# A change to a kernel

A Trainium2 kernel in raw Bass. Each change is traced through the code before it is run; then its result is given, and at the end why.

## The inputs

From the reference program:

~~~python
D_MODEL = 1024
BATCH = 1
SEQ = 512
DEPTH = 2
DEC_BATCH = 8
DEC_SEQ = 1
PAST_LEN = 2048
PAGE_SIZE = 128
N_A = DEPTH // 2
N_B = DEPTH - N_A
PLE_DIM = 256
EPS = 1e-6
GLA_HEADS = 4
GLA_DK = D_MODEL // 2
GLA_DV = D_MODEL
GLA_HK = GLA_DK // GLA_HEADS
GLA_HV = GLA_DV // GLA_HEADS
GATE_RANK = 16
GATE_NORM = 16.0
CHUNK = 64
GLA_IN = 2 * GLA_DK + 2 * GLA_DV + GATE_RANK
SB_HEADS = 16
SB_HD = D_MODEL // SB_HEADS
SB_WIDTH = SB_HEADS * SB_HD
Q_BLOCK = 128
SB_BIAS_INIT = -8.0
kernel_name = 'yoco_gla_stickbreaking_step'
_drawn_inputs = setup_inputs
def setup_inputs(seed: int = 0) -> dict:
    key = jax.random.key(seed)
    ks = jax.random.split(key, 24)
    n_pages = PAST_LEN // PAGE_SIZE
    n_pool = (DEC_BATCH * n_pages * 5) // 4
    def nrm(k, shape, scale=1.0):
        return jax.random.normal(k, shape, jnp.float32) * scale
    perm = jax.random.permutation(ks[5], n_pool)[:DEC_BATCH * n_pages]
    page_table = perm.reshape(DEC_BATCH, n_pages).astype(jnp.int32)
    return {
        'x_prompt': nrm(ks[0], (BATCH, SEQ, D_MODEL)),
        'x_sample': nrm(ks[1], (DEC_BATCH, DEC_SEQ, D_MODEL)),
        'state_gla': nrm(ks[2], (N_A, DEC_BATCH, GLA_HEADS, GLA_HK, GLA_HV), 0.3),
        'cache_k': nrm(ks[3], (n_pool, PAGE_SIZE, SB_HEADS, SB_HD)),
        'cache_v': nrm(ks[4], (n_pool, PAGE_SIZE, SB_HEADS, SB_HD)),
        'page_table': page_table,
        'p_prompt': nrm(ks[6], (DEPTH, BATCH, SEQ, PLE_DIM)),
        'p_sample': nrm(ks[7], (DEPTH, DEC_BATCH, DEC_SEQ, PLE_DIM)),
        'g_pre': 1.0 + nrm(ks[8], (DEPTH, D_MODEL), 0.05),
        'w_ple_gate': nrm(ks[9], (DEPTH, D_MODEL, D_MODEL), D_MODEL ** -0.5),
        'w_ple_up': nrm(ks[10], (DEPTH, PLE_DIM, D_MODEL), 0.5 * PLE_DIM ** -0.5),
        'g_ple': 1.0 + nrm(ks[11], (DEPTH, D_MODEL), 0.05),
        'gla_w_in': nrm(ks[12], (N_A, D_MODEL, GLA_IN), D_MODEL ** -0.5),
        'gla_w_gk2': nrm(ks[13], (N_A, GATE_RANK, GLA_DK), GATE_RANK ** -0.5),
        'gla_b_gk': nrm(ks[14], (N_A, GLA_DK), 0.1),
        'gla_g_out': 1.0 + nrm(ks[15], (N_A, GLA_HV), 0.05),
        'gla_w_out': nrm(ks[16], (N_A, GLA_DV, D_MODEL), 0.5 * GLA_DV ** -0.5),
        'g_kv': 1.0 + nrm(ks[17], (D_MODEL,), 0.05),
        'w_kv': nrm(ks[18], (D_MODEL, 2 * SB_WIDTH), D_MODEL ** -0.5),
        'sb_w_in': nrm(ks[19], (N_B, D_MODEL, 2 * SB_WIDTH), D_MODEL ** -0.5),
        'sb_bias': SB_BIAS_INIT + nrm(ks[22], (N_B, SB_HEADS), 0.3),
        'sb_w_out': nrm(ks[20], (N_B, SB_WIDTH, D_MODEL), 0.5 * SB_WIDTH ** -0.5),
        'g_final': 1.0 + nrm(ks[21], (D_MODEL,), 0.05),
    }
def setup_inputs(seed=0):
    import zlib
    import numpy as np
    out = dict(_drawn_inputs(seed))
    spreads = {}
    factors = {'cache_k': 8.0,
     'cache_v': 7.744,
     'g_ple': 8.0,
     'gla_g_out': 4.168,
     'sb_w_in': 8.0,
     'sb_bias': 8.0,
     'sb_w_out': 7.562}
    for name, (base, spread) in spreads.items():
        noise = np.random.default_rng([zlib.crc32(name.encode()), seed]).standard_normal(out[name].shape)
        drawn = base * np.exp(spread * noise) if base else spread * noise
        out[name] = __import__('jax').numpy.asarray(drawn.astype(out[name].dtype))
    for name, factor in factors.items():
        out[name] = (out[name] * factor).astype(out[name].dtype)
    return out
~~~

## The kernel

This version passes the check below. Parts that the changes do not touch are left out, as marked.

~~~python
import concourse.bass as bass
from concourse import mybir
from contextlib import ExitStack
F32 = mybir.dt.float32
F32R = mybir.dt.float32r
BF16 = mybir.dt.bfloat16
I32 = mybir.dt.int32
ALU = mybir.AluOpType
ACT = mybir.ActivationFunctionType
AX = mybir.AxisListType
P = 128
D = 1024
KT = D // P
NP_TOK = 512
NS = 8
T = NP_TOK + NS
H2 = T // 2
TB = NP_TOK // P
# ... lines 19 to 25 left out
SH, HD = 16, 64
NPG = 16
# ... lines 28 to 53 left out
NSB = len(S_BLOCKS)
# ... lines 55 to 64 left out
assert _n == NPAGES
FEW = PAGES_THROUGH[PHASES["up0"][0] - 1]
SLOT_OF = [i % 8 if i < S_WIDE else (i - S_WIDE) % 4 for i in range(NSB)]
# ... lines 68 to 73 left out
QUAD = 4
PAIR_BUF, PAIR_TURN = {}, {}
for _p in range(1, NJOBS // 2):
# ... lines 77 to 79 left out
    PAIR_TURN[_p] = sum(b == PAIR_BUF[_p] for b in PAIR_BUF.values())
ZW = NPG * P + SH
ZBANKS = ((1, 256, (1,)), (0, 512, (0, 2)), (2, 512, (3,)))
ZB = {0: (0, 0), 2: (0, P), 1: (1, 0), 3: (2, 0)}
PSEG = {0: 0, 2: 128, 1: 512, 3: 768}
SEG = {0: 0, 2: 129, 1: 514, 3: 771}
NZ = P * (1 + 2 + 3 + 4)
AB = {0: (3, 0), 1: (4, 0), 3: (4, 384), 2: (1, 256)}
AO = {0: 0, 1: 512, 3: 896, 2: 1024}
# ... lines 89 to 115 left out
QUADS = NPAGES // QUAD
PER_SAMPLE = NPG // QUAD
class Steps:
    def __init__(self, engine, sem):
        self.engine, self.sem, self.n = engine, sem, 0
# ... lines 121 to 128 left out
def build(nc, x_prompt, x_sample, state_gla, cache_k, cache_v, page_table, p_prompt, p_sample,
# ... lines 130 to 132 left out
    with ExitStack() as ctx:
        top = [(nc.sbuf_base + 63) // 64 * 64]
        def at(name, shape, dt, offset):
            return nc.alloc_sbuf_tensor_at(name, shape, dt, offset=offset)
        def size(shape, dt=F32):
            n = 2 if dt == BF16 else 4
            for s in shape[1:]:
                n *= s
            return (n + 63) // 64 * 64
        def new(name, shape, dt=F32):
            t = at(name, shape, dt, top[0])
            top[0] += size(shape, dt)
            assert top[0] <= nc.sbuf_usable_end, (name, top[0] - nc.sbuf_usable_end)
            return t
        hT = new("hT", [P, KT, T])
# ... lines 148 to 153 left out
        work = new("work", [P, 4, T])
        sqacc = new("sqacc", [P, T])
        rstd = new("rstd", [P, T])
# ... lines 157 to 171 left out
        ssq, srt, srstd = new("ssq", [P, 4]), new("srt", [P, 4]), new("srstd", [P, 4])
        off_ring = top[0]
        slot = [new(f"slot{i}", [P, D]) for i in range(4)]
        off_zq = top[0]
        zs = new("zs", [P, ZW])
        zall = at("zall", [P, NPG, P], F32, off_zq)
        qb = new("qb", [P, 2, D])
        offA = top[0]
        xa_hi, xa_lo = new("xa_hi", [P, KT, T], F32R), new("xa_lo", [P, KT, T], F32R)
        off_phase = top[0]
        top[0] = off_zq
        xs = new("xs", [P, HV])
        hsA, hsB = new("hsA", [P, SV, P]), new("hsB", [P, SV, P])
        qkS = new("qkS", [P, HV])
        vS = new("vS", [P, HV])
        qmask = new("qmask", [P, GH, NS, SW])
        gS, ogS, sgS, upS = (new(n, [P, HV]) for n in ("gS", "ogS", "sgS", "upS"))
        psS = new("psS", [SW, PLE])
        pTs = new("pTs", [P, 2, SW])
        fold = new("fold", [P, P])
        m8 = new("m8", [P, NS])
        mb = new("mb", [P, NS, SW])
        lrS = new("lrS", [SW, RANK])
        lrT = new("lrT", [RANK, SW])
        assert top[0] <= offA, top[0] - offA
        kmask = work[:, 2:4, :].rearrange("p a b -> p (a b)")[:, 0:NS * P].rearrange("p (b n) -> p b n", b=NS)
        top[0] = off_phase
        offB = off_phase
        qT = new("qT", [P, GH, NP_TOK])
        kT = new("kT", [P, GH, NP_TOK])
        gkT = new("gkT", [P, GH, NP_TOK])
        off_s0 = top[0]
        vtok = new("vtok", [P, TB, D])
        dec = new("dec", [P, GH, NCH])
        top[0] = off_s0 + size([P, TB, D]) + size([P, P])
        gT = new("gT", [P, KT, NP_TOK])
        off_small = top[0]
        chmask = new("chmask", [P, NP_TOK])
        attmask = new("attmask", [P, P])
        w2 = new("w2", [RANK, GH * HK])
        off_gla = top[0]
        kdtok = new("kdtok", [P, 2, TB, P])
        attT = new("attT", [P, 2, NP_TOK])
        off_states = top[0]
        states = new("states", [P, NCH, HV])
        gE, gD = ([at(f"{n}{i}", [P, NP_TOK], F32, off_states + (2 * i + e) * size([P, NP_TOK])) for i in range(2)]
                  for e, n in enumerate(("gE", "gD")))
        end_gla = top[0]
        xin = at("xin", [P, TB, D], F32, off_phase)
        vrows = at("vrows", [NVEC, P], F32, off_s0)
        s0 = at("s0", [P, NS * GH, HV], F32, off_s0)
        assert off_s0 + size([P, NS * GH, HV]) <= off_small
        up0T = [at(f"up0T{i}", [P, 4, NP_TOK], F32, o) for i, o in enumerate((off_phase + 2 * size([P, KT, T]), off_small))]
        oP = offA + size([P, KT, T])
        pin0 = at("pin0", [P, TB, PLE], F32, oP)
        pT_hi, pT_lo = (at(n, [P, 2, NP_TOK], F32R, oP + size([P, TB, PLE]) + i * size([P, 2, NP_TOK]))
                        for i, n in enumerate(("pT_hi", "pT_lo")))
        xn = {1: at("xn1", [P, KT, T], F32, offB), 2: at("xn2", [P, KT, T], F32, offA), 3: at("xn3", [P, KT, T], F32, oP)}
        xb_hi, xb_lo = (at(n, [P, KT, T], F32R, offB + i * size([P, KT, T])) for i, n in enumerate(("xb_hi", "xb_lo")))
        top[0] = offA
        q1T = new("q1T", [P, KT, NP_TOK])
        K1T = new("K1T", [P, KT, T])
        assert top[0] <= off_phase
        top[0] = offB + 2 * size([P, KT, T])
        g1T = new("g1T", [P, KT, T])
        off_V1 = top[0]
        V1 = new("V1", [P, TB, D])
        assert end_gla <= nc.sbuf_usable_end
        off_slots = nc.sbuf_usable_end // 64 * 64 - 4 * D * 4
        assert off_slots >= off_gla and off_slots + D * 4 >= top[0]
        slot += [at(f"slot{4 + i}", [P, D], F32, off_slots + (1 + i) % 4 * D * 4) for i in range(4)]
        up1T = at("up1T", [P, KT, T], F32, off_V1)
        pT1_hi, pT1_lo = (at(n, [P, 2, T], F32R, oP + i * size([P, 2, T])) for i, n in enumerate(("pT1_hi", "pT1_lo")))
        pin1 = at("pin1", [P, TB, PLE], F32, offA)
        ps1 = at("ps1", [NS, PLE], F32, offA + size([P, TB, PLE]))
        ystage = at("ystage", [P, TB, D], F32, offB)
        ysrow = at("ysrow", [NS, D], F32, offB + size([P, TB, D]))
        bmask, ob = qb[:, 0, :], qb[:, 1, :]
        ssig = at("ssig", [P, PAST], F32, off_zq + size([P, ZW]))
        scum = at("scum", [P, PAST + 1], F32, off_V1)
# ... lines 252 to 258 stand in the diff
        sA = {name: bank[b][:, 0:HV] for name, b in S_BANK.items()}
        sB, sC = bank[3], bank[2]
        def chunk_bank(c):
            return bank[6 + c % 2][:, (c // 2 % 2) * HV:(c // 2 % 2 + 1) * HV]
        sems = {}
        def S(name):
            if name not in sems:
                sems[name] = ctx.enter_context(nc.semaphore(name))
            return sems[name]
        block = ctx.enter_context(nc.Block())
        def weight_pair_source(p):
            name = phase_of(2 * p)
            o = (2 * p - PHASES[name][0]) * P
            w, c0 = {"q": (gla_w_in[0], 0), "k": (gla_w_in[0], 512), "v": (gla_w_in[0], 1024),
                     "g": (gla_w_in[0], 2048), "wo0": (gla_w_out[0], 0), "ple0": (w_ple_gate[0], 0),
                     "q1": (sb_w_in[0], 0), "g1": (sb_w_in[0], D), "K": (w_kv, 0), "V": (w_kv, D),
                     "wo1": (sb_w_out[0], 0), "ple1": (w_ple_gate[1], 0)}[name]
            return w.rearrange("(k p) n -> p k n", p=P)[:, :, c0 + o:c0 + o + 2 * P]
        def raw_pair(p):
            name = phase_of(2 * p)
            return w_raw[:, p % 2, :].rearrange("p (k n) -> p k n", k=2 if name[:2] == "up" else KT)
        def whole_view(j):
            return w_unsplit[PAIR_BUF[j // 2]].rearrange("p (k n) -> p k n", k=KT)[:, :, P * (j % 2):P * (j % 2 + 1)]
        def pair_buffer(p):
            return w_unsplit[PAIR_BUF[p]].rearrange("p (k n) -> p k n", k=KT)
        def split_views(j):
            k = 2 if phase_of(j)[:2] == "up" else KT
            n = 1024 // k
            return (raw_pair(j // 2)[:, :, n * (j % 2):n * (j % 2) + n],
                    w_hi[j % 2][:].rearrange("p (k n) -> p k n", k=k),
                    w_lo[j % 2][:].rearrange("p (k n) -> p k n", k=k))
        def tokens_of(x_set):
            return T if x_set >= 3 else NP_TOK
        def x_parts(n):
            hi, lo = (xa_hi, xa_lo) if X_SETS[n // KT] == "A" else (xb_hi, xb_lo)
            t = tokens_of(n // KT)
            return hi[:, n % KT, 0:t], lo[:, n % KT, 0:t]
        def x_order(n):
            return X_SPLIT.index(n // KT) * KT + n % KT
        def x_whole(n):
            return xn[n // KT][:, n % KT, 0:tokens_of(n // KT)]
        def x_gain(n):
            g0 = X_GAIN[n // KT]
            if g0 is None:
                return None
            c = g0 + (n % 2 if g0 == GOUT else n % KT)
            return gcol[:, c:c + 1]
        def last_tile(name):
            j0, n, _ = PHASES[name]
            return tiles_through(j0 + n - 1)
        def halves(ap):
            return ap.rearrange("p (t n) -> p t n", t=2)
        def by_feature(ap):
            return ap.rearrange("p (v g t) -> p v g t", v=SV, g=GH)
        assert max(map(query_job, range(NS))) < PHASES["g1"][0]
        @block.sync
        def _(sp):
            for r0, n, v in ((0, 16, g_pre), (16, 16, g_ple), (32, 8, g_kv), (GFINAL, 8, g_final),
                             (GOUT, 2, gla_g_out), (BGK, 4, gla_b_gk)):
                flat = v if len(v.shape) == 1 else v.rearrange("a b -> (a b)")
                sp.dma_start(vrows[r0:r0 + n, :], flat.rearrange("(r c) -> r c", c=P)).then_inc(S("vec_in"), 16)
            sp.dma_start(biasrow[0:1, 0:SH], sb_bias).then_inc(S("bias_in"), 16)
            sp.wait_ge(S("s_zero"), 2)
            for g in range(GH):
                sp.dma_start(xs[SW * g:SW * g + NS, :], x_sample[:, 0, g * HV:(g + 1) * HV]).then_inc(S("xs_in"), 16)
            sp.dma_start(psS[0:NS, :], p_sample[0, :, 0, :]).then_inc(S("xs_in"), 16)
            def slot_free(e):
                before = SLOT_LAST[e]
                if before is None:
                    return
                if before < NSB:
                    sp.wait_ge(S("s_used"), before + 1)
                elif before < NSB + NPAGES:
                    sp.wait_ge(S("k_used"), before - NSB + 1)
                else:
                    sp.wait_ge(S("v_used"), (before - NSB - NPAGES) // QUAD + 1)
            def load_block(i):
                name, k = S_BLOCKS[i]
                w, c0 = {"qk": (gla_w_in[0], 0), "v": (gla_w_in[0], 1024), "g": (gla_w_in[0], 2048), "wo": (gla_w_out[0], 0),
                         "up": (w_ple_up[0], 0), "ple": (w_ple_gate[0], 0), "q1": (sb_w_in[0], 0)}[name]
                slot_free(i)
                sp.dma_start(slot[SLOT_OF[i]][:], w[k * P:(k + 1) * P, c0:c0 + D]).then_inc(S(f"slot_in{SLOT_OF[i]}"), 16)
# ... lines 341 to 377 left out
        def _(pool):
# ... lines 379 to 436 left out
            part = bmask.rearrange("p (h d) -> p h d", d=HD)
            own.then(nc.gpsimd.affine_select(out=part, in_=part, compare_op=ALU.not_equal, fill=1.0, base=0,
                                             pattern=[[1, SH], [0, HD]], channel_multiplier=-1))
            own.then(nc.gpsimd.affine_select(out=part, in_=part, compare_op=ALU.not_equal, fill=1.0, base=32,
                                             pattern=[[1, SH], [0, HD]], channel_multiplier=-1))
            own.then(nc.gpsimd.affine_select(out=part, in_=part, compare_op=ALU.not_equal, fill=1.0, base=64,
                                             pattern=[[1, SH], [0, HD]], channel_multiplier=-1))
            nc.gpsimd.affine_select(out=part, in_=part, compare_op=ALU.not_equal, fill=1.0, base=96,
                                    pattern=[[1, SH], [0, HD]], channel_multiplier=-1).then_inc(S("bmask"), 1)
# ... lines 446 to 448 left out
        def _(act):
# ... lines 450 to 575 left out
            def v_rows(u):
# ... lines 577 to 579 left out
                nc.scalar.copy(vtok[:, :, u * P:(u + 1) * P], bank[4].rearrange("p (b n) -> p b n", b=TB)).then_inc(S("v_out"), 1)
# ... lines 581 to 683 left out
            def kv_tile(t):
                u = t % 8
                dst = V1[:, :, u * P:(u + 1) * P]
# ... lines 687 to 691 left out
                nc.scalar.copy(dst, bank[4].rearrange("p (b n) -> p b n", b=TB))
# ... lines 693 to 699 left out
                if t % 4 == 3:
                    out = (k_sample if t < 8 else v_sample)[:, 0].rearrange("b h d -> b (h d)")
                    c0 = (u - 3) * P
                    act.dma_start(out[:, c0:c0 + 512], sqacc[0:NS, 0:512]).then_inc(S("kv_ss"), 16)
                if t == 15:
                    act.dma_start(v_prompt[0].rearrange("(b p) h d -> p b (h d)", p=P), V1[:, :, :]).then_inc(S("v_st"), 16)
            def sample_sigmoids(g):
                act.wait_ge(S("z_t"), g + 1)
                c = slice(g * 512, (g + 1) * 512)
                nc.scalar.activation(scum[:, c], bank[6 + g % 2], ACT.Sigmoid, bias=nbiascol[:], scale=-HD ** -0.5)
                nc.scalar.activation(ssig[:, c], bank[6 + g % 2], ACT.Sigmoid, bias=biascol[:],
                                     scale=HD ** -0.5).then_inc(S("s1_sig"), 1)
# ... lines 712 to 714 left out
            def head_sigmoids(h):
                if h >= 2:
                    act.wait_ge(S("at_t"), h - 1)
                for e, (bk, cols, blocks) in enumerate(ZBANKS):
                    act.wait_ge(S("z_p"), h * len(ZBANKS) + e + 1)
                    for q in blocks:
                        c0, n = ZB[q][1], (q + 1) * P
                        nc.scalar.activation(pcum[h % 2][:, SEG[q]:SEG[q] + n], bank[bk][:, c0:c0 + n], ACT.Sigmoid,
                                             bias=nbiasbc[:, h:h + 1], scale=-HD ** -0.5)
                    p0 = PSEG[blocks[0]]
                    nc.scalar.activation(psig[h % 2][:, p0:p0 + cols], bank[bk][:, 0:cols], ACT.Sigmoid,
                                         bias=biasbc[:, h:h + 1], scale=HD ** -0.5).then_inc(S("sig_p"), 1)
# ... lines 727 to 753 left out
            for c in range(2):
                act.wait_ge(S("pt"), 3 + c)
                nc.scalar.copy(pT1_hi[:, c, 0:NP_TOK], bank[4 + c])
                nc.scalar.copy(pT1_hi[:, c, NP_TOK:T], bank[(3, 6)[c]][:, 0:NS]).then_inc(S("pt_hi"), 1)
            act.wait_ge(S("v_used"), NPAGES // QUAD)
# ... lines 759 to 780 left out
            for k in range(KT):
                act.wait_ge(S("yt_t"), k + 1)
                nc.scalar.copy(ystage[:, :, k * P:(k + 1) * P], bank[4 + k % 2].rearrange("p (b n) -> p b n", b=TB))
                nc.scalar.copy(ysrow[:, k * P:(k + 1) * P], bank[6 + k % 2][0:NS, 0:P]).then_inc(S("y_out"), 1)
        @block.vector
        def _(dve):
# ... lines 787 to 811 left out
            def recip(i):
                dve.wait_ge(S("r_sqrt"), i + 1)
                t = NP_TOK if i < 2 else T
# ... lines 815 to 915 left out
            nc.vector.tensor_copy(hT[:, :, NP_TOK:T].rearrange("p (g v) t -> p v g t", v=SV),
                                  by_feature(sB[:, 0:HV])[:, :, :, 0:NS]).then_inc(S("s_h"), 1)
            s_recip(3)
            def score_pages(job, part=0, parts=1):
                pages = pages_at(job - 1)
                for n in pages[len(pages) * part // parts:len(pages) * (part + 1) // parts]:
                    at, b = slot[SLOT_OF[NSB + n]][:], n // NPG
                    if on_pool(n):
                        dve.wait_ge(S("k_mul_pool"), pool_pages(n + 1))
                    else:
                        dve.wait_ge(S("qb_in"), b + 1)
                        dve.wait_ge(S(f"slot_in{SLOT_OF[NSB + n]}"), 16 * SLOT_TURN[NSB + n])
                        own.then(nc.vector.tensor_tensor(at, at, qb[:, b % 2, :], ALU.mult))
                    nc.vector.tensor_reduce(zall[:, n % NPG, b * SH:(b + 1) * SH], at.rearrange("p (h d) -> p h d", d=HD),
# ... lines 930 to 985 left out
            attm = attmask[:].bitcast(I32).unsqueeze(1).to_broadcast([P, TB, P])
            dve.wait_ge(S("att_zero"), 1)
            for u in range(8):
# ... lines 989 to 995 left out
                if u % 2 == 0:
                    dve.wait_ge(S("att_mm"), h + 1)
                    nc.vector.copy_predicated(attT[:, h % 2, :].rearrange("p (b n) -> p b n", b=TB), attm,
                                              bank[5].rearrange("p (b n) -> p b n", b=TB)).then_inc(S("att_out"), 1)
# ... lines 1000 to 1029 left out
            def add_gated(j, u, up, n):
                t = T if wide(j) else NP_TOK
# ... lines 1032 to 1034 left out
                    score_pages(j, 0, 2)
                dve.wait_ge(S("sigm"), n + 1)
                own.then(nc.vector.tensor_tensor(g, g, up, ALU.mult))
                nc.vector.tensor_tensor(hT[:, u, 0:t], hT[:, u, 0:t], g, ALU.add).then_inc(S("h_new"), 1)
            for u in range(8):
                j = PHASES["wo0"][0] + u
                add_residual(j, u)
                score_pages(j)
            for u in range(8):
                j = PHASES["ple0"][0] + u
                if u == 0:
                    recip(1)
                add_gated(j, u, up0T[u // 4][:, u % 4, :], 8 + u)
                score_pages(j, 1, 2)
            for u in range(8):
                j = PHASES["q1"][0] + u
                if u == 0:
                    recip(2)
                normed(j, q1T[:, u, :])
                score_pages(j)
            def sample_rows(b):
                dve.wait_ge(S("v_used"), (b + 1) * PER_SAMPLE)
                if b == 0:
                    dve.wait_ge(S("bmask"), 1)
                nc.vector.tensor_tensor(ob.rearrange("p (t n) -> p t n", t=2), pp[3][:, :, :],
                                        bmask.rearrange("p (t n) -> p t n", t=2), ALU.mult).then_inc(S("ob"), 1)
            def sample_gate(b):
                dve.wait_ge(S("sf_mm"), b + 1)
                nc.vector.tensor_tensor(g1T[:, :, NP_TOK + b], g1T[:, :, NP_TOK + b], bank[6][:, 0:KT],
                                        ALU.mult).then_inc(S("so1_used"), 1)
            score_pages(PHASES["g1"][0])
            for i in range(24):
                u = i % 8
                j = PHASES["g1"][0] + i
                if 8 <= i < 23:
                    split_lo(j + 1)
                quad = i - 8
                done = quad // PER_SAMPLE - 1 if quad > 0 and quad % PER_SAMPLE == 0 else None
                if done is not None:
                    sample_rows(done)
                if i < 8:
                    normed(j, g1T[:, u, :])
                    if i >= 4:
                        x_lo(4 * KT + 2 * i - 8, hT[:, 2 * i - 8, :])
                        x_lo(4 * KT + 2 * i - 7, hT[:, 2 * i - 7, :])
                    dve.wait_ge(S("sigm"), 16 + u + 1)
                    nc.vector.tensor_tensor(g1T[:, u, :], g1T[:, u, :], work[:, 2 + u % 2, :], ALU.mult).then_inc(S("silu"), 1)
                elif i < 16:
                    normed(j, K1T[:, u, :])
                else:
                    if u >= 2:
                        dve.wait_ge(S("kv_t"), 8 + u - 1)
                    normed(j, work[:, 2 + u % 2, :])
                if i == 7:
                    split_lo(j + 1)
                if done is not None:
                    sample_gate(done)
                if i == 3:
                    nc.vector.memset(scum[:, PAST:PAST + 1], 1.0)
                    dve.wait_ge(S("s1_sig"), 4)
                    own.then(nc.vector.tensor_tensor_scan(scum[:, PAST - 1::-1], scum[:, PAST - 1::-1],
                                                          ones[:, 0:1].to_broadcast([P, PAST]), 1.0, ALU.mult, ALU.mult))
                    nc.vector.tensor_tensor(ssig[:], ssig[:], scum[:, 1:PAST + 1], ALU.mult).then_inc(S("a_s"), 1)
            for i in range(2):
                for q in range(TB):
                    c = SEG[q] + (q + 1) * P
                    own.did(nc.vector.memset(pcum[i][:, c:c + 1], 1.0))
            def head_products(h):
                A, C = psig[h % 2], pcum[h % 2]
                for e, (_, _, blocks) in enumerate(ZBANKS):
                    dve.wait_ge(S("sig_p"), h * len(ZBANKS) + e + 1)
                    for q in blocks:
                        n, s = (q + 1) * P, SEG[q]
                        rev = C[:, s + n - 1:s - 1:-1] if s else C[:, n - 1::-1]
                        own.did(nc.vector.tensor_tensor_scan(rev, rev, ones[:, 0:1].to_broadcast([P, n]), 1.0,
                                                             ALU.mult, ALU.mult))
                own.wait()
                for q in range(TB):
                    n, s = (q + 1) * P, SEG[q]
                    a = A[:, PSEG[q]:PSEG[q] + n]
# ... lines 1115 to 1128 stand in the diff
                quad = 16 + h
                if quad % PER_SAMPLE == 0:
                    sample_rows(quad // PER_SAMPLE - 1)
                if h % 2 == 0 and h:
                    gate_pair(h // 2 - 1)
                head_weights(h)
                if quad % PER_SAMPLE == 0:
                    sample_gate(quad // PER_SAMPLE - 1)
                if h + 1 < SH:
                    head_products(h + 1)
            gate_pair(SH // 2 - 1)
            sample_rows(NS - 1)
            sample_gate(NS - 1)
            for c in range(2):
                dve.wait_ge(S("pt_hi"), 3 + c)
                embed_lo(pT1_hi[:, c, 0:NP_TOK], pT1_lo[:, c, 0:NP_TOK], bank[4 + c], False)
                embed_lo(pT1_hi[:, c, NP_TOK:T], pT1_lo[:, c, NP_TOK:T], bank[(3, 6)[c]][:, 0:NS], True)
            j = PHASES["up1"][0]
            split_lo(j)
            split_lo(j + 1)
            dve.wait_ge(S("v_st"), 16)
            up_tiles(j, [up1T[:, c, :] for c in range(4)])
            split_lo(j + 2)
            up_tiles(j + 1, [up1T[:, 4 + c, :] for c in range(4)])
            for i in range(KT):
                x_lo(5 * KT + i, g1T[:, i, :])
            for u in range(8):
                j = PHASES["wo1"][0] + u
                split_lo(j + 1)
                add_residual(j, u)
                x_lo(6 * KT + u, hT[:, u, :])
            for u in range(8):
                j = PHASES["ple1"][0] + u
                split_lo(j + 1)
                if u == 0:
                    recip(3)
                add_gated(j, u, up1T[:, u, :], 24 + u)
            recip(4)
            for k in range(KT):
                if k >= 2:
                    dve.wait_ge(S("yt_t"), k - 1)
                nc.vector.scalar_tensor_tensor(work[:, 2 + k % 2, :], hT[:, k, :], gcol[:, GFINAL + k:GFINAL + k + 1],
                                               rstd[:], ALU.mult, ALU.mult).then_inc(S("y_t"), 1)
        @block.tensor
        def _(pe):
            pe.wait_ge(S("consts"), 1)
            pe.wait_ge(S("vec_in"), 96)
            nc.tensor.transpose(bank[7][:, 0:NVEC], vrows[:, :], ident[0:NVEC, 0:NVEC]).then_inc(S("gcol_t"), 1)
            def s_transposed(src):
                for v in range(SV):
                    last = nc.tensor.transpose(sB[:, v * P:(v + 1) * P], src[:, v * P:(v + 1) * P], ident[:])
                last.then_inc(S("s_t"), 1)
            def s_sum(i):
                pe.wait_ge(S("s_sq"), i)
                c = (0, 0, 2, 3)[i]
                nc.tensor.matmul(sC[:, 320:321], fold[:], ssq[:, c:c + 1], start=True, stop=True).then_inc(S("s_fold"), 1)
            def s_rows(name, hs):
                n = dict(S_STAGES)[name]
                out = sA[name]
                for k in range(n):
                    i = S_FIRST[name] + k
                    pe.wait_ge(S(f"slot_in{SLOT_OF[i]}"), 16 * SLOT_TURN[i])
                    w = slot[SLOT_OF[i]]
                    x = pTs[:, k, :] if name == "up" else hs[:, k % SV, SW * (k // SV):SW * (k // SV + 1)]
                    for g in range(GH):
                        if name == "qk":
                            cols = w[:].rearrange("p (s h n) -> p h s n", s=2, h=GH)[:, g]
                            dst = out[SW * g:SW * (g + 1), :].rearrange("p (s n) -> p s n", s=2)
                        else:
                            cols, dst = w[:, g * HV:(g + 1) * HV], out[SW * g:SW * (g + 1), :]
                        last = nc.tensor.matmul(dst, x, cols, start=(k == 0), stop=(k == n - 1), skip_group_check=True)
                    last.then_inc(S("s_used"), 1)
            def product(j, x0, wait_x=False):
                m = tiles_through(j) - 1
                if unsplit(j):
                    pe.wait_ge(S(f"w_in{PAIR_BUF[j // 2]}"), 16 * PAIR_TURN[j // 2])
                else:
                    pe.wait_ge(S("w_split"), splits_through(j))
                if m >= 2:
                    pe.wait_ge(S("evac"), m - 1)
# ... lines 1209 to 1272 left out
            def token_major(src, done, samples=True):
                for b in range(TB):
                    last = nc.tensor.transpose(bank[4][:, b * P:(b + 1) * P], src[:, b * P:(b + 1) * P], ident[:])
                if samples:
                    last = nc.tensor.transpose(bank[5][0:NS, 0:P], src[:, NP_TOK:T], ident[:])
# ... lines 1278 to 1303 left out
            for k in range(KT):
                if k >= 3:
                    pe.wait_ge(S("x_T"), k - 2)
                for b in range(TB):
# ... lines 1308 to 1350 left out
            def s_attend(b):
# ... lines 1352 to 1354 left out
                for h in range(GH):
                    last = nc.tensor.matmul(sB[SW * h:SW * (h + 1), HV:2 * HV], qmask[:, h, b, :], s0[:, b * GH + h, :],
                                            start=(b == 0), stop=(b == NS - 1), skip_group_check=True)
# ... lines 1358 to 1400 left out
            def gla_scores(h):
# ... lines 1402 to 1406 left out
                for b in range(TB):
# ... lines 1408 to 1411 left out
                for b in range(TB):
# ... lines 1413 to 1425 left out
            def gla_output(h):
                pe.wait_ge(S("att_out"), h + 1)
                pe.wait_ge(S("st_step"), (h + 1) * NCH)
                for vt in range(2):
                    for b in range(TB):
                        nc.tensor.matmul(bank[6 + vt][:, b * P:(b + 1) * P],
                                         vtok[:, b, h * HV + vt * P:h * HV + (vt + 1) * P],
                                         attT[:, h % 2, b * P:(b + 1) * P], start=(b == 0), stop=False, skip_group_check=True)
                    for c in range(1, NCH):
                        last = nc.tensor.matmul(bank[6 + vt][:, c * CH:(c + 1) * CH],
                                                states[:, c - 1, vt * P:(vt + 1) * P],
                                                qT[:, h, c * CH:(c + 1) * CH], start=False, stop=(c == NCH - 1),
                                                skip_group_check=True)
                last.then_inc(S("o_mm"), 1)
            def gla_square_sum(h):
                pe.wait_ge(S("o_out"), h + 1)
                pe.wait_ge(S("kd_out"), min(h + 2, GH))
                for vt in range(2):
                    last = nc.tensor.matmul(bank[4], ones[:], work[:, vt, 0:NP_TOK], start=(vt == 0), stop=(vt == 1))
                last.then_inc(S("oss_mm"), 1)
            for u in range(8):
                h = u // 2
                product(PHASES["g"][0] + u, 0)
                if u == 0:
                    v_tile(7)
                if u % 2 == 0:
                    if h:
                        gla_output(h - 1)
                    gla_scores(h)
                else:
                    if h:
                        gla_square_sum(h - 1)
                    gla_states(h)
                queries_at(PHASES["g"][0] + u)
            def embedded(pin, c, bk):
                for b in range(TB):
                    last = nc.tensor.transpose(bank[bk][:, b * P:(b + 1) * P], pin[:, b, c * P:(c + 1) * P], ident[:])
                return last
            gla_output(GH - 1)
            pe.wait_ge(S("p_in"), 16)
            embedded(pin0, 0, 5).then_inc(S("pt"), 1)
            gla_square_sum(GH - 1)
            pe.wait_ge(S("p_ready"), 1)
            embedded(pin0, 1, 5).then_inc(S("pt"), 1)
            for u in range(2):
                up_product(PHASES["up0"][0] + u, pT_hi, pT_lo, 2)
                queries_at(PHASES["up0"][0] + u)
            for u in range(8):
                product(PHASES["wo0"][0] + u, KT, wait_x=(u == 0))
                if u:
                    add_squares(1, u - 1)
                queries_at(PHASES["wo0"][0] + u)
            for u in range(8):
                product(PHASES["ple0"][0] + u, 2 * KT, wait_x=(u == 0))
                if u == 0:
                    add_squares(1, KT - 1)
                else:
                    add_squares(2, u - 1)
                queries_at(PHASES["ple0"][0] + u)
            for u in range(8):
                product(PHASES["q1"][0] + u, 3 * KT, wait_x=(u == 0))
                if u == 0:
                    add_squares(2, KT - 1)
                queries_at(PHASES["q1"][0] + u)
            def kv_transposes(t):
                pe.wait_ge(S("evac"), PHASES["K"][2] + t + 1)
                if t:
                    pe.wait_ge(S("kv_out"), t)
                token_major(K1T[:, t, :] if t < 8 else work[:, 2 + t % 2, :], S("kv_t"))
            def sample_scores_back(g):
                if g == 0:
                    pe.wait_ge(S("k_used"), NPAGES)
                    pe.wait_ge(S("r_sqrt"), 3)
                if g >= 2:
                    pe.wait_ge(S("s1_sig"), g - 1)
                for c in range(4):
                    last = nc.tensor.transpose(bank[6 + g % 2][:, c * P:(c + 1) * P], zall[:, g * 4 + c, :], ident[:])
                last.then_inc(S("z_t"), 1)
            def sample_weights_back(g):
                if g == 0:
                    pe.wait_ge(S("a_s"), 1)
                if g >= 2:
                    pe.wait_ge(S("zs_out"), g - 1)
                for c in range(4):
                    j = g * 4 + c
                    last = nc.tensor.transpose(bank[6 + g % 2][:, c * P:(c + 1) * P], ssig[:, j * P:(j + 1) * P], ident[:])
                last.then_inc(S("a_t"), 1)
            def scores(h):
                i, r = h // 2, (h % 2) * HD
                for e, (bk, _, blocks) in enumerate(ZBANKS):
                    if h:
                        pe.wait_ge(S("sig_p"), (h - 1) * len(ZBANKS) + e + 1)
                    for q in blocks:
                        c0, n = ZB[q][1], (q + 1) * P
                        nc.tensor.matmul(bank[bk][:, c0 + n - P:c0 + n], identb[:], maskneg[:],
                                         start=(q != 2), stop=False, skip_group_check=True)
                    for q in blocks:
                        c0, n = ZB[q][1], (q + 1) * P
                        last = nc.tensor.matmul(bank[bk][:, c0:c0 + n], q1T[r:r + HD, i, q * P:(q + 1) * P],
                                                K1T[r:r + HD, i, 0:n], start=False, stop=True, skip_group_check=True)
                    last.then_inc(S("z_p"), 1)
            def weights_back(h):
                pe.wait_ge(S("a_p"), h + 1)
                if h:
                    pe.wait_ge(S("at_out"), h)
                for kb in (0, 1, 3, 2):
                    bk, c0 = AB[kb]
                    if bk == ZBANKS[0][0] and h + 1 < SH:
                        pe.wait_ge(S("sig_p"), (h + 1) * len(ZBANKS) + 1)
                    for q in range(kb, TB):
# ... lines 1536 to 1551 stand in the diff
                e0 = NSB + NPAGES + m0
                for e in range(e0, e0 + QUAD):
                    pe.wait_ge(S(f"slot_in{SLOT_OF[e]}"), 16 * SLOT_TURN[e])
                if j0 == 0 and b:
                    pe.wait_ge(S("so1_used"), b)
                for t in range(2):
                    for g in range(QUAD):
                        c = (j0 + g) * P + b * SH
                        last = nc.tensor.matmul(pp[3][32 * g:32 * g + 32, t, :], zs[:, c:c + 32],
                                                slot[SLOT_OF[e0 + g]][:, t * 512:(t + 1) * 512],
                                                start=(j0 == 0), stop=(j0 == NPG - QUAD), skip_group_check=True)
                last.then_inc(S("v_used"), 1)
            def sample_features(b):
                pe.wait_ge(S("ob"), b + 1)
                for i in range(KT):
                    last = nc.tensor.matmul(bank[6][:, i:i + 1], ob[:, i * P:(i + 1) * P], ones[:, 0:1], start=True, stop=True)
                last.then_inc(S("sf_mm"), 1)
            pe.wait_ge(S("qb_in"), NS)
            for i in range(24):
                product(PHASES["g1"][0] + i, (4 if i >= 8 else 3) * KT, wait_x=(i == 8))
                if i in (1, 2):
                    sample_scores_back(2 * i - 2)
                    sample_scores_back(2 * i - 1)
                if i in (5, 6):
                    sample_weights_back(2 * i - 10)
                    sample_weights_back(2 * i - 9)
                if i == 8:
                    pe.wait_ge(S("zs_out"), 4)
                    pe.wait_ge(S("zs_pad"), 1)
                if i >= 8:
                    if i > 8 and (i - 8) % PER_SAMPLE == 0:
                        sample_features((i - 8) // PER_SAMPLE - 1)
                    value_quad(QUAD * (i - 8))
                if i >= KV_LAG + 8:
                    kv_transposes(i - KV_LAG - 8)
            for t in range(16 - KV_LAG, 16):
                kv_transposes(t)
            scores(0)
            pe.wait_ge(S("kv_out"), 16)
# ... lines 1591 to 1604 stand in the diff
            pe.wait_ge(S("u1_out"), KT)
            for c in range(2):
                embedded(pin1, c, 4 + c)
                nc.tensor.transpose(bank[(3, 6)[c]][:, 0:NS], ps1[:, c * P:(c + 1) * P],
                                    ident[0:NS, 0:NS]).then_inc(S("pt"), 1)
            for u in range(2):
                up_product(PHASES["up1"][0] + u, pT1_hi, pT1_lo, 4)
            for u in range(8):
                product(PHASES["wo1"][0] + u, 5 * KT, wait_x=(u == 0))
            for u in range(8):
                product(PHASES["ple1"][0] + u, 6 * KT, wait_x=(u == 0))
                if u == 0:
                    square_sum(3)
            square_sum(4)
            for k in range(KT):
                pe.wait_ge(S("y_t"), k + 1)
                if k >= 2:
                    pe.wait_ge(S("y_out"), k - 1)
                src = work[:, 2 + k % 2, :]
                for b in range(TB):
                    nc.tensor.transpose(bank[4 + k % 2][:, b * P:(b + 1) * P], src[:, b * P:(b + 1) * P], ident[:])
                nc.tensor.transpose(bank[6 + k % 2][0:NS, 0:P], src[:, NP_TOK:T], ident[:]).then_inc(S("yt_t"), 1)
KV_LAG = 1
_INS = ['x_prompt', 'x_sample', 'state_gla', 'cache_k', 'cache_v', 'page_table', 'p_prompt', 'p_sample',
        'g_pre', 'w_ple_gate', 'w_ple_up', 'g_ple', 'gla_w_in', 'gla_w_gk2', 'gla_b_gk', 'gla_g_out', 'gla_w_out',
        'g_kv', 'w_kv', 'sb_w_in', 'sb_bias', 'sb_w_out', 'g_final']
_OUTS = [(1, 512, 1024), (8, 1, 1024), (1, 1, 4, 128, 256), (1, 8, 4, 128, 256),
         (1, 512, 16, 64), (1, 512, 16, 64), (8, 1, 16, 64), (8, 1, 16, 64)]
def kernel(**inputs):
    import numpy as _np
    import concourse.bacc as _bacc
    from concourse import mybir as _mybir
    from concourse.bass_utils import run_bass_kernel_spmd as _run
    nc = _bacc.Bacc("TRN2", target_bir_lowering=False, num_devices=1)
    arrays, args = {}, []
    for name in _INS:
        a = _np.ascontiguousarray(inputs[name])
        arrays[f"in_{name}_dram"] = a
        args.append(nc.dram_tensor(f"in_{name}_dram", a.shape, _mybir.dt.from_np(a.dtype), kind="ExternalInput").ap())
    for i, shape in enumerate(_OUTS):
        args.append(nc.dram_tensor(f"out_{i}_dram", shape, F32, kind="ExternalOutput").ap())
    build(nc, *args)
    r = _run(nc, [arrays], core_ids=[0])
    return tuple(r.results[0][f"out_{i}_dram"] for i in range(len(_OUTS)))
~~~

## The check

Each version is built for the chip and then run in the instruction-level simulator with its race detector on. The run must end, and the outputs must be finite and agree with the reference within bounds. A version can fail by a data race, a semaphore race, a deadlock, NaN or inf, wrong values, a read of memory that it has not written, or a refusal by the build. The simulator fills memory that was never written with NaN and refuses most reads of bytes that still belong to an earlier tile. The race detector takes semaphore waits and drains, with what follows from them, as order. Queue order serves between TensorE's matmuls and transposes, except in the row-tile case below; on another engine it does not order a compute instruction's write after an earlier compute instruction's read, whatever the distance. It also counts as data races, when nothing orders them, two engines on one PSUM bank and 32-partition quadrant, reads included; two matmuls from different row tiles of one tiling mode into one bank and quadrant; and two Pool instructions in which different Q7 cores both read or both write the same 16 partitions, the cores being counted from each operand's start partition. A wait on an engine's compute instruction covers its earlier compute instructions. Most reads of SBUF or PSUM bytes last written under another tensor's name are refused, padding included.

## Change 1, to the kernel above

~~~diff
--- before.py
+++ after.py
@@ -252,7 +252,8 @@
         pz = size([P, NZ + 4])
         psig = [at(f"psig{i}", [P, NZ], F32, offB + i * pz) for i in range(2)]
         pcum = [at(f"pcum{i}", [P, NZ + 4], F32, offB + (2 + i) * pz) for i in range(2)]
-        pat = at("pat", [P, NZ], F32, offB + 4 * pz)
+        pat = [at(f"pat{i}", [P, NZ], F32, offB + (4 + i) * pz) for i in range(2)]
+        assert 6 * pz <= 2 * size([P, KT, T])
         w_unsplit = [w_raw[:, 0, :], w_raw[:, 1, :]] + [at(f"w_unsplit{i}", [P, 2048], F32, off_split + i * 8192)[:] for i in range(2)]
         pp = [ctx.enter_context(nc.psum_tensor(f"pp{i}", [P, 2, 512], F32)) for i in range(4)]
         bank = [pp[i // 2][:, i % 2, :] for i in range(8)]
@@ -1115,14 +1116,14 @@
                     last = nc.vector.tensor_tensor(a, a, C[:, s + 1:s + n + 1], ALU.mult)
                 last.then_inc(S("a_p"), 1)
             def gate_pair(i):
-                dve.wait_ge(S("o_p"), 2 * i + 2)
+                dve.wait_ge(S("o_p"), i + 1)
                 nc.vector.tensor_tensor(g1T[:, i, 0:NP_TOK], bank[5], g1T[:, i, 0:NP_TOK], ALU.mult).then_inc(S("u1_out"), 1)
             def head_weights(h):
                 dve.wait_ge(S("at_t"), h + 1)
-                if h:
-                    dve.wait_ge(S("o_p"), h)
+                if h >= 2:
+                    dve.wait_ge(S("o_p"), h // 2)
                 for bk, b0, c0, n in ((3, 0, 0, 512), (4, 0, 512, 512), (1, 256, 1024, 256)):
-                    last = nc.vector.tensor_copy(pat[:, c0:c0 + n], bank[bk][:, b0:b0 + n])
+                    last = nc.vector.tensor_copy(pat[h % 2][:, c0:c0 + n], bank[bk][:, b0:b0 + n])
                 last.then_inc(S("at_out"), 1)
             head_products(0)
             for h in range(SH):
@@ -1536,16 +1537,17 @@
                         last = nc.tensor.transpose(bank[bk][:, c0 + (q - kb) * P:c0 + (q - kb + 1) * P],
                                                    psig[h % 2][:, PSEG[q] + kb * P:PSEG[q] + (kb + 1) * P], ident[:])
                 last.then_inc(S("at_t"), 1)
-            def values(h):
-                r = (h % 2) * HD
-                pe.wait_ge(S("at_out"), h + 1)
-                if h >= 2 and h % 2 == 0:
-                    pe.wait_ge(S("u1_out"), h // 2)
+            def values(i):
+                pe.wait_ge(S("at_out"), 2 * i + 2)
+                if i:
+                    pe.wait_ge(S("u1_out"), i)
                 for kb in range(TB):
                     n = (TB - kb) * P
-                    last = nc.tensor.matmul(bank[5][r:r + HD, kb * P:NP_TOK], V1[:, kb, h * HD:(h + 1) * HD],
-                                            pat[:, AO[kb]:AO[kb] + n], start=(kb == 0), stop=(kb == TB - 1),
-                                            skip_group_check=True)
+                    for e in range(2):
+                        h, r = 2 * i + e, e * HD
+                        last = nc.tensor.matmul(bank[5][r:r + HD, kb * P:NP_TOK], V1[:, kb, h * HD:(h + 1) * HD],
+                                                pat[e][:, AO[kb]:AO[kb] + n], start=(kb == 0), stop=(kb == TB - 1),
+                                                skip_group_check=True)
                 last.then_inc(S("o_p"), 1)
             def value_quad(m0):
                 b, j0 = m0 // NPG, m0 % NPG
@@ -1591,14 +1593,15 @@
             for h in range(SH):
                 if h + 1 < SH:
                     scores(h + 1)
+                if (15 + h) % PER_SAMPLE == 0:
+                    value_quad(QUAD * (15 + h))
                 weights_back(h)
                 if (16 + h) % PER_SAMPLE == 0:
                     sample_features((16 + h) // PER_SAMPLE - 1)
-                    values(h)
-                    value_quad(QUAD * (16 + h))
                 else:
                     value_quad(QUAD * (16 + h))
-                    values(h)
+                if h % 2:
+                    values(h // 2)
             sample_features(NS - 1)
             pe.wait_ge(S("so1_used"), NS)
             pe.wait_ge(S("p1_in"), 32)
~~~

### Trace

1. Hunks in order.
 - Layout: `pat` becomes `pat[0]`, `pat[1]` at `offB + 4*pz` and `offB + 5*pz`, with a new assert.
 - DVE: `gate_pair(i)` waits `o_p` i+1. `head_weights(h)` waits `o_p` h//2 for h>=2 and writes `pat[h % 2]` from banks 3, 4 and 1.
 - PE: `values(i)` takes two heads, waits `at_out` 2i+2 and `u1_out` i, writes bank 5, and increments `o_p` once.
 - PE loop: quads 16, 20, 24, 28 move to the next iteration, after `scores(h + 1)`. `values` runs only for odd h.

2. Space. NZ = 1280, so `pz` = size of 1284 floats = 5136 B, rounded to 5184 B. Six make 31104 B. `2 * size([P, KT, T])` = 2 * 16640 = 33280 B, so the assert holds. `pat[1]` spans 25920 to 31040 from `offB`, below `g1T` at 33280. It shares bytes with `xb_lo`. The first write to `pat[1]` follows `at_t` 2, which follows all products of the g1 loop on the PE queue. The later `x_lo(5 * KT + i, ...)` calls run on DVE after `gate_pair(7)` has waited `o_p` 8. Closed.

3. Are all bytes of `pat[e]` written under that name before being read? The copies fill 0:512, 512:1024 and 1024:1280. The reads are 0:512, 512:896, 1024:1280 and 896:1024. `values(0)` waits `at_out` 2, which covers heads 0 and 1. Closed.

4. Reuse of `pat`. At h=2, `head_weights` waits `o_p` 1, so `values(0)` is done with `pat[0]`. At h=3 the same count covers `pat[1]`. At h=9 the wait is 4, covering `values(3)`, heads 6 and 7. At h=15 it is 7, covering `values(6)`. The increment sits on the final matmul, and the Trainium skill's TensorE page says matmuls complete in program order. Closed.

5. Interleaved groups in bank 5. For e=0 the output is partitions 0:64, for e=1 it is 64:128. Both contract over all 128 partitions, so the row tile is the same and the column tiles differ. Does the `start` of e=1 clear the bits of e=0? The Trainium skill's PSUM page says `first_mm` clears the bank only on the quadrants written: 0 and 1 for e=0, 2 and 3 for e=1. The kb=0 matmul covers all 512 columns. `values(1)` waits `u1_out` 1 before overwriting what `gate_pair(0)` reads; `values(7)` waits 7. Closed.

6. Quad coverage. The g1 loop issues quads 0 to 15. At h=0 none is issued. At h=1, (15+1)%4 is 0, so quad 16 is issued, then 17. h=2 issues 18 and h=3 issues 19. h=4 issues none, and h=5 issues 20 and 21. h=13 issues 28 and 29, and h=15 issues 31. All 32 are issued once, in order. `sample_rows(4)` at DVE h=4 needs `v_used` 20, met by quads 0 to 19.

7. Can the moved quad deadlock? Quad 16 has b=4 and waits `so1_used` 4. That is `sample_gate(3)` on DVE at h=0, after `head_weights(0)` (needs `at_t` 1) and after `sf_mm` 4. PE issued both `weights_back(0)` and `sample_features(3)` at h=0. Quad 20 at h=5 needs `so1_used` 5, from DVE h=4, which needs `at_t` 5 and `sf_mm` 5, both from PE h=4. At the last pair, `values(7)` needs `at_out` 16 and `u1_out` 7; `gate_pair(6)` runs at DVE h=14. No cycle in the printed lines. The load lines for slots are left out, but these quads come no earlier relative to each other.

8. The removed even `values(h)` also carried a wait: `pe.wait_ge(S("at_out"), h + 1)` at the end of every iteration. What did it protect besides `pat`? `head_weights(h)` reads banks 3, 4 and 1, the last as `(1, 256, 1024, 256)`. `weights_back(h + 1)` still waits `at_out` h+1 before its own writes. But `scores` comes ahead of it in the next iteration, and `ZBANKS` begins `(1, 256, (1,))`, so `scores` writes bank 1 columns 0:256.

9. By hand, h=0 into h=1. PE at h=0: `scores(1)`, then `weights_back(0)`, which waits `a_p` 1 and, before bank 1, `sig_p` 4; it increments `at_t` to 1. `sample_features(3)` waits `ob` 4. No `values` follows, since 0%2 is 0. PE at h=1 starts `scores(2)`: `pe.wait_ge(S("sig_p"), (h - 1) * len(ZBANKS) + e + 1)` with head 2, e=0 gives `sig_p` 4, already met. It then writes bank 1 on all 128 partitions. On DVE, `head_weights(0)` waits `at_t` 1, copies banks 3 and 4, then reads bank 1 columns 256:512.

10. Does another wait order that read before `scores(2)`? `ob` 4 comes from `sample_rows(3)`, which precedes `head_weights(0)` on DVE, so it says nothing of the copy. `sig_p` 4 comes from ACT `head_sigmoids(1)`, whose `at_t` wait is skipped for h<2 and whose inputs are the `z_p` of `scores(1)`. The `so1_used` 4 wait, which would cover `head_weights(0)`, is in `value_quad(64)`, placed after `scores(2)`. `at_out` 1 is first waited in `weights_back(1)`, later still. Nothing orders the pair.

11. Do the disjoint columns excuse it? No: the Trainium skill's PSUM page states that two engines on one bank and quadrant at once collide even at disjoint columns. Both accesses cover every quadrant of bank 1. The same gap recurs at h=3: `scores(4)` against `head_weights(2)`, where `at_out` 3 is not yet waited and quad 18 waits only for slots. In iterations with even h>=2, the preceding `values` waited `at_out` h, which covers it: at h=2, `at_out` 2 precedes `scores(3)`. So the gap opens at every odd h up to 13; at h=15 there is no `scores(16)`.

12. Weighing. Storage, counts, groups and quad order all hold. The lost `at_out` wait leaves the bank 1 read of even heads unordered with the next `scores`, from the first trip. The two are also close in time, since DVE copies two banks first while PE is free to go on. The forecast is a PSUM bank data race, PE write of bank 1 in `scores(2)` against the DVE copy in `head_weights(0)`.

Verdict before the run: it fails with a data race (chance of passing: 4 in 100).

### Result

The version failed with a data race.

~~~text
PsumBankConflict: PSUM bank conflict (core 0): DVE READ(pp0) and the earlier PE WRITE(pp0) both use PSUM bank 1, partitions 0-31, and nothing orders them: the earlier instruction is PE instruction #2629 and engine DVE is only synchronized with PE instructions through #2620.
Prior Instruction I-10241 :  PE Matmult wait:S[sig_p]>=4 out=[dt.float32@pp0_set+640:[[1024, 128], [1, 128]]] in=[dt.bfloat16@maskneg_61_set:[[128, 128], [1, 128]], dt.bfloat16@identb_60_set:[[128, 128], [1, 128]]] start_tensor_calc=True stop_tensor_calc=False tile_size=(128, 128) tile_position=(0, 0) 
Current Instruction I-6644 : DVE TensorCopy out=[dt.float32@pat0_153_set+1024:[[1280, 128], [1, 256]]] in=[dt.float32@pp0_set+768:[[1024, 128], [1, 256]]]  update:S[at_out]++1
~~~

## Trying a fix

Steps 8 to 11 found it. PE I-10241, waiting only `sig_p` 4, is the `maskneg` matmul of `scores(2)`; DVE I-6644, which raises `at_out`, is the `pat0` copy of `head_weights(0)`. Bank 1 needs `at_out` h before each `scores(h + 1)`; one wait restores that for every head.

~~~diff
--- before.py
+++ after.py
@@ -1593,4 +1593,6 @@
             for h in range(SH):
                 if h + 1 < SH:
+                    if h:
+                        pe.wait_ge(S("at_out"), h)
                     scores(h + 1)
                 if (15 + h) % PER_SAMPLE == 0:
~~~

`at_out` h marks the last bank 1 copy of `head_weights(h - 1)`, so the DVE read ends before the next PE write, and before the ACT read that follows it. The new risk is a deadlock, but that copy needs only `at_t` h, `o_p` (h - 1)//2 and quads up to 14 + h, all issued by iteration h - 1. The two `pat` buffers and paired matmuls stay. A hidden fault in a left-out line remains possible. Chance of passing: 92 in 100.

The patched version passed the check.

The pass bears out the cause. The patch cures the fault; it was not run on a chip. `scores(h + 1)` can no longer overlap the copies of `head_weights(h - 1)`, and at even h the wait repeats what `values` gave. It could equally stand inside `scores`. The forecast's "needs only" is false: `head_products(h - 1)`, earlier on DVE, also waits `sig_p` 3h, which ACT raises in `head_sigmoids(h - 1)` from the `z_p` of `scores(h - 1)`, issued in time.

## Why change 1 failed

The deciding rule allows no two engines on one PSUM bank and 32-partition quadrant unordered, reads included, whatever the columns. It comes from the check and from the page that step 11 names. Before the change, the `at_out` h+1 wait in `values(h)` kept `head_weights(h)` ahead of `scores(h + 2)`. On a chip an overlap raises `PSUM_COLLISION` and can corrupt the read; whether the two overlap there is not run.

The trace in hindsight. The forecast was right. Steps 9 and 10 decided it: `scores(2)` is held only by `sig_p` 4; `ob` 4 does not cover the copy, and `so1_used` 4, which does, is waited only after `scores(2)`.

Step 8 is false in one phrase, "at the end of every iteration". In iterations 0, 4, 8 and 12 of the earlier loop, `value_quad(QUAD * (16 + h))` followed `values(h)`; the wait was in every iteration, but not always last. The finding is unaffected.

The result settles step 11's question whether disjoint columns excuse the pair: they do not. The recurrence at odd h up to 13 is not run separately, but follows from the same waits. The patched version keeps the moved quads and the paired `values`, so the check objects to nothing that steps 2 to 7 passed.

To carry over. When a consumer is called every second iteration instead of every one, list each wait it carried and find what else that wait protected. Here the check is every PE write into a PSUM bank that DVE still reads, even in other columns.
